# A change to a kernel

A Trainium2 kernel in raw Bass. Each change is traced through the code before it is run; then its result is given, and at the end why.

## The inputs

From the reference program:

~~~python
D_MODEL = 1024
BATCH = 1
SEQ = 1024
DEPTH = 2
CHUNK = 64
N_MIXERS = 2
N_ATT_LAYERS = (DEPTH + 1) // 2
N_RWKV_LAYERS = DEPTH // 2
N_VRES = max(N_RWKV_LAYERS - 1, 0)
ATT_HEAD_DIM = 64
ATT_Q_HEADS = D_MODEL // ATT_HEAD_DIM
ATT_KV_HEADS = 4
ATT_GROUP = ATT_Q_HEADS // ATT_KV_HEADS
ATT_Q_DIM = ATT_Q_HEADS * ATT_HEAD_DIM
ATT_KV_DIM = ATT_KV_HEADS * ATT_HEAD_DIM
ATT_WINDOW = 128
WINDOW_CHUNKS = ATT_WINDOW // CHUNK
ROPE_THETA = 10000.0
MAX_POS_OFFSET = 4096
NEG_INF = -1e30
RWKV_HEAD = 64
RWKV_HEADS = D_MODEL // RWKV_HEAD
DECAY_LORA = 64
AAA_LORA = 64
MV_LORA = 32
GATE_LORA = 128
GN_EPS = 64e-5
FFN_HIDDEN = ((-(-8 * D_MODEL // 3) + 255) // 256) * 256
EPS = 1e-6
kernel_name = 'hybrid_swa_sink_rwkv7_adaln'
~~~

The reference program's inputs, by name, type and shape:

~~~text
x: float32 [1, 1024, 1024]
c: float32 [1, 1024]
positions: int32 [1, 1024]
ada_w: float32 [2, 1024, 6144]
ada_b: float32 [2, 6144]
norm1_g: float32 [2, 1024]
norm2_g: float32 [2, 1024]
attn_w_in: float32 [1, 1024, 1536]
attn_w_out: float32 [1, 1024, 1024]
attn_q_norm: float32 [1, 64]
attn_k_norm: float32 [1, 64]
attn_sinks: float32 [1, 16]
rk_mu: float32 [1, 6, 1024]
rk_w_rkv: float32 [1, 3, 1024, 1024]
rk_w0: float32 [1, 1024]
rk_w1: float32 [1, 1024, 64]
rk_w2: float32 [1, 64, 1024]
rk_a0: float32 [1, 1024]
rk_a1: float32 [1, 1024, 64]
rk_a2: float32 [1, 64, 1024]
rk_v0: float32 [0, 1024]
rk_v1: float32 [0, 1024, 32]
rk_v2: float32 [0, 32, 1024]
rk_g1: float32 [1, 1024, 128]
rk_g2: float32 [1, 128, 1024]
rk_k_k: float32 [1, 1024]
rk_k_a: float32 [1, 1024]
rk_r_k: float32 [1, 16, 64]
rk_ln_w: float32 [1, 1024]
rk_ln_b: float32 [1, 1024]
rk_w_out: float32 [1, 1024, 1024]
ffn_w_in: float32 [2, 1024, 5632]
ffn_w_out: float32 [2, 2816, 1024]
~~~

## The kernel

This version passes the check below. Parts that the changes do not touch are left out, as marked.

~~~python
import itertools
import math
from contextlib import ExitStack
import numpy as np
import concourse.bass as bass
from concourse import mybir
F32 = mybir.dt.float32
F32R = mybir.dt.float32r
I32 = mybir.dt.int32
ALU = mybir.AluOpType
ACT = mybir.ActivationFunctionType
AX = mybir.AxisListType
P = 128
# ... lines 14 to 19 left out
HEAD = 64
# ... lines 21 to 23 left out
VDIM = 256
CHUNK = 64
# ... lines 26 to 30 left out
PAIRS = KC
LEVELS = [1, 2, 4, 8, 16, 32]
# ... lines 33 to 56 left out
C_IDENT = 0
C_ONES = C_IDENT + P
C_BLOCK = C_ONES + P
C_ROT = C_BLOCK + P
C_IDST = C_ROT + P
C_STRICT = C_IDST + CHUNK
C_CAUSAL = C_STRICT + CHUNK
C_FIRST = C_CAUSAL + CHUNK
C_LEVEL = C_FIRST + P
C_FREQ = C_LEVEL + len(LEVELS) * CHUNK
# ... lines 67 to 85 left out
square_done add_done nms_done nln_done root_done t_done n_hi n_lo mod_done mod_vec o_lo
# ... lines 87 to 95 left out
    def at(self, n):
        return self.sem, (self.base + n) * self.unit
    def passed(self, n):
        self.base += n
def build_program(nc, t):
    ctx = ExitStack()
    with ctx:
        stage = [0]
        def sb(name, shape, dt=F32, c=ctx):
            stage[0] += 1
            return c.enter_context(nc.sbuf_tensor(f"{name}_{stage[0]}", shape, dt))
# ... lines 107 to 113 left out
        for line in SIGNALS.split():
            names, _, unit = line.partition("*")
# ... lines 116 to 128 left out
        ps = ctx.enter_context(nc.psum_tensor("ps", [P, 8, HALF], F32))
# ... lines 130 to 135 left out
        def product(pe, out, w_hi, w_lo, x_hi, x_lo, kc=KC, first=True, last=True):
            for k in range(kc):
                pe.matmul(out, w_hi(k), x_hi(k), start=first and k == 0, stop=False)
                pe.matmul(out, w_hi(k), x_lo(k), start=False, stop=False)
                ins = pe.matmul(out, w_lo(k), x_hi(k), start=False, stop=last and k == kc - 1)
            return ins
# ... lines 142 to 219 left out
        def at_gaps(places, *lists):
            groups = [[] for _ in range(1 + max(max(at) for at in places))]
# ... lines 222 to 288 left out
        def projection_tiles(plan, norm_bank):
# ... lines 290 to 292 left out
            for h in range(NH):
                for p in range(3):
# ... lines 295 to 302 left out
                    if p < 2:
                        makes, lows = mix_steps(plan, h, [p + 1, 3 + p])
                        at = [2 * k for k in range(KC)]
                        pairs = [a + b for a, b in zip(makes, lows)]
                        more.append((at, pairs))
# ... lines 308 to 387 left out
        def layer_block(layer, plan, gate, first_slot=None):
            NW, AHEAD = 4, 2
# ... lines 390 to 398 left out
            with ExitStack() as c:
# ... lines 400 to 440 left out
                signals = {n: sig(n) for n in (
                    "whi wlo tile_done x_done silu_done act_mul act_hi act_done square_done add_done nms_done nln_done root_done "
                    "t_done n_hi n_lo mod_done mod_vec raw_done q_rt m2_done v_out o_lo taken taken_lora lora1_act").split()}
                whi, wlo, tile_done, x_done, silu_done, act_mul, act_hi, act_done, square_done, add_done, nms_done, nln_done, \
                    root_done, t_done, n_hi, n_lo, mod_done, mod_vec, raw_done, q_rt, m2_done, v_out, o_lo, taken, taken_lora, lora1_act = signals.values()
# ... lines 446 to 453 left out
                sc_done, masked, mx_step, nm_done = sig("sc_done"), sig("sc_masked"), sig("mx_step"), sig("nm_done")
# ... lines 455 to 475 left out
                with nc.Block() as block:
                    @block.sync
                    def _(sp):
# ... lines 479 to 515 left out
                        for step, *e in plan.order:
# ... lines 517 to 560 left out
                            if step == "part" and tiles[e[0]][0] == "rkv" and e[1] == 0 and tiles[e[0]][-1] > 1:
                                n = tiles[e[0]][-1]
                                keep(n - 2)
                                if n in (KC + 1, 4 * KC + 1):
                                    h = n // (4 * KC)
                                    i = [x[:2] for x in plan.norms].index((2, h))
                                    sp.wait_ge(*t_done.at(KC * (i + 1)))
# ... lines 568 to 582 left out
                    def _(pool):
# ... lines 584 to 591 left out
                        for step, *e in plan.order:
                            if step == "part" and e[1] == 0:
                                split(top[e[0]] + AHEAD)
                            elif step == "add":
# ... lines 596 to 601 left out
                                else:
                                    pool.wait_ge(*t_done.at(KC * max(i - 1, 0)))
# ... lines 604 to 620 left out
                    def _(act):
                        made = [ready]
                        def split(upto):
                            while made[0] < min(upto + 1, len(slots)):
                                n = made[0]
                                act.wait_ge(*w_in[n % NW].at(n // NW + 1))
                                act.activation(wh[n % NW][:, :, :], wr[n % NW][:, :, :], ACT.Copy).then_inc(*whi.up)
# ... lines 628 to 638 left out
                        def high_part(u):
# ... lines 640 to 642 left out
                            act.activation(hi[:, group_heads(u), token_tile(u)], pair_bank(u, 0), ACT.Copy).then_inc(*o_hi.up)
                        for step, *e in plan.order:
                            if step == "part":
# ... lines 646 to 653 left out
                                elif kind == "qk" and stop == KC:
# ... lines 655 to 660 left out
                                    act.activation(qraw[(n - 1) % 2][:, :], ps[:, bank, :], ACT.Copy,
                                                   scale=vec[:, V_QKG + idx:V_QKG + idx + 1]).then_inc(*raw_done.up)
                                elif kind == "rkv" and stop == KC:
# ... lines 664 to 666 left out
                                    act.activation(sg[(n - 1) % 2][:, :], ps[:, bank, :], ACT.Copy).then_inc(*taken.up)
                            elif step == "mix":
# ... lines 669 to 676 left out
                                act.activation(mixed(hi, ah, h, mix, k), tn[q % 2][:, :], ACT.Copy).then_inc(*mix_hi.up)
                            elif step == "lsplit":
                                n, = e
                                act.wait_ge(*lora_w_in[n % 2].at(n // 2 + 1))
                                act.activation(lwh[n % 2][:, :, :], lr[n % 2][:, :, :], ACT.Copy).then_inc(*lora_w_hi.up)
                            elif step == "lact":
# ... lines 683 to 685 left out
                                act.activation(lf[:, :], ps[:, 3, :], (ACT.Tanh, ACT.Copy, ACT.Sigmoid)[n % 3]).then_inc(*lora1_act.up)
                            elif step == "lora2":
# ... lines 688 to 694 left out
                                else:
                                    act.activation(af[m % 2][:, :], ps[:, 5 + m % 2, :], ACT.Copy).then_inc(*taken_lora.up)
# ... lines 697 to 721 left out
                            elif step == "apply" and e[1] < KC:
# ... lines 723 to 726 left out
                                act.wait_ge(*t_done.at(KC * i + k + 1))
# ... lines 728 to 739 left out
                            elif step == "zsplit":
                                h, k = e
                                act.activation(hi[:, k, half[h]], xt[:, k, half[h]], ACT.Copy).then_inc(*z_hi.up)
# ... lines 743 to 747 left out
                    def _(pe):
                        def chunks(x, k0, k1):
                            return lambda k: x[:, k0 + k, :]
                        def gemm(g, start, stop):
# ... lines 752 to 758 left out
                            if kind == "down":
                                if idx == 0:
                                    pe.wait_ge(*act_done.at(((n - 1 - NH * KC) // KC + 1) * FS))
                                for f, s in enumerate(use):
                                    ins = product(pe, out, lambda k: wh[s % NW][:, idx, :], lambda k: wl[s % NW][:, idx, :],
                                                  lambda k: ah[:, f, :], lambda k: al[:, f, :], kc=1, first=f == 0, last=f == FS - 1)
                            elif kind == "ada":
                                pe.wait_ge(*piece_done.at(n * KC))
                                for j in range(KC):
                                    ins = pe.matmul(out[:, j:j + 1], acc[(n - 1) % 2][:, j * P:(j + 1) * P], con[:, C_ONES:C_ONES + 1], start=True, stop=True)
                            elif kind == "v":
                                for q in range(2):
                                    tok = slice(h * HALF + (2 * idx + q) * P, h * HALF + (2 * idx + q + 1) * P)
                                    for i, s in enumerate(use):
# ... lines 773 to 775 left out
                                        ins = product(pe, out[:, q * VDIM:(q + 1) * VDIM], lambda k: hi[:, 4 * i + k, tok], lambda k: lo[:, 4 * i + k, tok],
                                                      lambda k: w_hi[:, k, :], lambda k: w_lo[:, k, :], kc=4, first=i == 0, last=i == 1)
                            else:
                                s, x = use[0] % NW, half[(3 * h + idx[0]) % 2] if kind == "rkv" else half[h]
                                for k in range(start, stop):
# ... lines 781 to 790 left out
                                    ins = product(pe, out, lambda _: wh[s][:, k, :], lambda _: wl[s][:, k, :],
                                                  lambda _: hi[:, k, x], lambda _: lo[:, k, x], kc=1, first=k == 0, last=k == KC - 1)
                            if stop == KC:
                                ins.then_inc(*tile_done.up)
# ... lines 795 to 801 left out
                        def scores(u):
# ... lines 803 to 807 left out
                            for j in range(GROUP):
                                for s, ch in ((0, 0), (1, 1), (0, 1), (1, 0)):
# ... lines 810 to 814 left out
                                    else:
                                        k = kb[rows, a, 0:CHUNK].unsqueeze(1).to_broadcast([HEAD, 2, CHUNK])
                                    ins = pe.matmul(pair_bank(u, s)[ch * CHUNK:(ch + 1) * CHUNK, j, :], q, k, start=True, stop=True)
                            ins.then_inc(*sc_done.up)
                        def turn(u):
                            pe.wait_ge(*p_done.at(u + 1))
                            for s in range(2):
                                for j in range(GROUP):
                                    ins = pe.transpose(pair_bank(u, s)[:, j, :], pb[u % 2][:, s, j, :], con[:, C_IDENT:C_IDENT + P])
                                ins.then_inc(*tp_done[s].up)
                        def values(u):
# ... lines 826 to 830 left out
                            for ch in range(2):
                                for s in range(2):
                                    kv = (2 * a + s) * HEAD
                                    v = vsh[:, p % 4, kv:kv + HEAD] if ch == 0 else vt[:, p, kv:kv + HEAD]
                                    ins = pe.matmul(pair_bank(u, 0)[s * HEAD:(s + 1) * HEAD, :, ch * CHUNK:(ch + 1) * CHUNK], v,
                                                    pt[s][:, :, ch * CHUNK:(ch + 1) * CHUNK], start=True, stop=True)
                                    if ch == 1:
                                        ins.then_inc(*pv_done[s].up)
                        for step, *e in plan.order:
# ... lines 840 to 850 left out
                            elif step == "lora1":
# ... lines 852 to 856 left out
                                product(pe, ps[:, 3, :], lambda _: lwh[0][:, k, :], lambda _: lwl[0][:, k, :], lambda _: ah[:, k % 2, :],
                                        lambda _: al[:, k % 2, :], kc=1, first=k == 0, last=k == KC - 1).then_inc(*lora_k.up)
                            elif step == "lora2":
# ... lines 860 to 865 left out
                                product(pe, ps[:, 5 + m % 2, :], lambda _: lwh[1][:, j, :], lambda _: lwl[1][:, j, :], lambda _: lh[:, :],
                                        lambda _: ll[:, :], kc=1).then_inc(*lora2_done.up)
# ... lines 868 to 876 left out
                    def _(dve):
# ... lines 878 to 910 left out
                        def rope():
                            n = [0]
                            def after(ins):
                                ins.then_inc(*ang_step.up)
# ... lines 915 to 922 left out
                            for j, quarter in enumerate((0.0, 0.25)):
                                after(dve.tensor_scalar(turns, ang, 1.0 / TWO_PI, quarter, ALU.mult, ALU.add))
# ... lines 925 to 931 left out
                                after(dve.tensor_scalar(red, red, quarter * TWO_PI, ANG_MAX, ALU.add, ALU.min))
# ... lines 933 to 949 left out
                        def maximum(u):
# ... lines 951 to 953 left out
                            if u < 2:
                                mask = con[:, C_FIRST:C_FIRST + P].unsqueeze(1).to_broadcast([P, HG, P])
                                src = pb[a].rearrange("p s j n -> p (s j) n")
                                dve.tensor_tensor(src, both_banks(u), mask, ALU.add).then_inc(*masked.up)
                                dve.wait_ge(*masked.at(u + 1))
# ... lines 959 to 967 left out
                        def weigh(u):
# ... lines 969 to 975 left out
                            dve.tensor_tensor(pv, pv, den[:, a, :].unsqueeze(2).to_broadcast([P, HG, P]), ALU.mult).then_inc(*p_done.up)
# ... lines 977 to 985 left out
                        for step, *e in plan.order:
# ... lines 987 to 1001 left out
                            elif step == "apply":
# ... lines 1003 to 1010 left out
                                if k < KC:
# ... lines 1012 to 1018 left out
                                    dve.scalar_tensor_tensor(tn[k % 2][:, :], xt[:, k, half[h]], gain[:, n * KC + k:n * KC + k + 1],
                                                             total[h][:, :], ALU.mult, ALU.mult).then_inc(*t_done.up)
# ... lines 1021 to 1079 left out
                for x in (square_done, add_done, t_done, n_hi):
# ... lines 1081 to 1087 left out
                if front:
                    for x, n in ((raw_done, 20), (q_rt, 20), (m2_done, 20), (v_out, 4), (cact_done, 1), (piece_done, plan.pieces),
                                 (ang_step, plan.angles), (red_done, 2), (trig_done, 2), (aux_done, 20), (qln_done, 20), (m1_done, 20),
                                 (q_sum, 20), (q_out, 20), (zeroed, 1), (sc_done, NU), (masked, 2), (mx_step, 2 * NU), (nm_done, NU),
                                 (exp_done, NU), (den_step, 2 * NU), (p_done, NU), (o_hi, NU)):
                        x.passed(n)
                    for x in (*tp_done, *pt_out, *pv_done):
                        x.passed(NU)
        def wkv_phase(first_slot):
            scr = t["scratch"]
            w0, w0_lo, w0_hi = first_slot
# ... lines 1099 to 1105 stand in the diff
            n_img, t_img = t["n_blocks"], t["t_blocks"]
            with ExitStack() as c:
                def st(name):
                    return sb(name, W8, c=c)
                def two(name):
                    return sb(name, [P, PAIRS, 2, CHUNK], c=c)
                rt, kt_, vt_, st_, at_ = st("r"), st("k"), [st(f"v{b}") for b in range(2)], st("decay_sig"), st("a")
                kk, rn, k2, lcum, lprev = st("kk"), st("rn"), st("k2"), st("lcum"), st("lprev")
# ... lines 1114 to 1121 stand in the diff
                nd = [sb(f"n_diag{b}", [DP, BLK * BLK], c=c) for b in range(2)]
                gk, arb = [two(f"ar_k{b}") for b in range(RING)], [st(f"r_b{b}") for b in range(RING)]
                inv = [st(f"inv_full_t{b}") for b in range(2)]
                btok, ktok = [st(f"b_tok{b}") for b in range(RING)], [st(f"k_tok{b}") for b in range(RING)]
                vtok, gt, bonus = ([st(f"{x}{b}") for b in range(n)] for x, n in (("v_tok", RING + 1), ("gate", 2), ("bonus", RING)))
                pend = [sb(f"p_end{b}", [P, PAIRS], c=c) for b in range(RING + 1)]
                state, xst, ust = st("state"), st("x_st"), st("u_st")
                yc, ysq, yn, z, bias = st("y_centred"), sq, st("y_norm"), [xt[:, :, n * CHUNK:(n + 1) * CHUNK] for n in range(NC)], st("bias")
                mean, var = sb("mean", [P, PAIRS], c=c), sb("var", [P, PAIRS], c=c)
                reset, reset_in = sb("reset", [P, HALF], c=c), sig("reset_in", 16)
                DEC = math.exp(-0.5)
                names = ("tiles_in v_in kk_done t1_done l_done mx_done rn_done ar_done bb_done kb_done bonus_done nt_done "
                         "arb_done g_out sq_done_w ss_done rt_done_w e_done eq_done pend_done v_tok b_tok k_tok v_out "
                         "b_out k_out ka_step k2_done lq_done kkn_done b_done rk_step rk_done bonus_ps g1_done g2_done "
                         "lev_mask x_done_w w_done tr_done t_done xs_done xe_done us_done ue_done s_step s_done y_done_w "
# ... lines 1137 to 1142 left out
                idst = con[:, C_IDST:C_IDST + CHUNK]
                def flat(x):
                    return x.rearrange("p a n -> p (a n)")
                def per_pair(cols):
                    return cols.unsqueeze(2).to_broadcast(W8)
                def column(v):
                    return per_pair(vec[:, v:v + PAIRS])
                def bank(b, j0=0, j1=PAIRS):
# ... lines 1151 to 1155 left out
                def quarter(b):
                    return ps[:, b, 0:QP * CHUNK].rearrange("p (a n) -> p a n", n=CHUNK)
                def image(x, h):
                    rows = x.rearrange("(a y) -> a y", a=PAIRS)[:, h * HEAD * (CHUNK + 1):h * HEAD * (CHUNK + 1) + HEAD * CHUNK]
                    return rows.rearrange("a (p n) -> p a n", n=CHUNK)
                def diagonal(x):
                    rows = x.rearrange("(b y) -> b y", b=DP)[:, 0:BLK * CHUNK]
                    return rows.rearrange("b (r n) -> b r n", n=CHUNK)[:, :, 0:BLK]
                def corner(x, size, off, rows, cols):
                    count = BLK // (2 * size)
                    y = x[:, off:off + count * 2 * size * DIAG].rearrange("p (g y) -> p g y", g=count)[:, :, 0:rows * BLK]
                    return y.rearrange("p g (r n) -> p g r n", n=BLK)[:, :, :, 0:cols]
                def periods(period):
                    def at(c):
                        return c if 0 <= c < NC else None
                    for c in range(-RING, NC + 2):
                        period(at(c + 3), at(c + 2), at(c + 1), at(c), at(c - 1), at(c - 2))
                with nc.Block() as block:
                    @block.sync
                    def _(sp):
# ... lines 1176 to 1202 left out
                        def blocks_in(ch):
# ... lines 1204 to 1206 left out
                            sp.dma_start(nd[b][:, :].rearrange("p (r n) -> p r n", n=BLK), diagonal(n_img[b])).then_inc(*nd_in.up)
                        def blocks_back(ch):
                            b = ch % 2
                            if ch == 0:
                                sp.wait_ge(*img_zero.at(8))
                            sp.wait_ge(*g["td_done"].at(ch + 1))
                            settle(sp)
                            sp.dma_start(diagonal(t_img[b, 0]), td[:, 0:BLK * BLK].rearrange("p (r n) -> p r n", n=BLK)).then_inc(*t_out.up)
# ... lines 1215 to 1221 stand in the diff
                            for h in range(2):
                                sp.dma_start(tdiag_t[b][h * HEAD:(h + 1) * HEAD, :, :], image(t_img[b, 1], h)).then_inc(*tt_in[b].up)
                        def zero_images():
                            sp.wait_ge(*g["zeros"].at(1))
                            for b in range(2):
                                for w in range(2):
# ... lines 1228 to 1251 left out
                    def _(pool):
# ... lines 1253 to 1273 left out
                        def bonus_and_bias(ch):
                            pool.wait_ge(*g["bonus_done"].at(ch + 1))
                            pool.tensor_tensor(bias[:, :, :], bonus[ch % RING][:, :, :], column(V_LNB), ALU.add).then_inc(*g["bias_done"].up)
# ... lines 1277 to 1298 left out
                    def _(act):
# ... lines 1300 to 1313 left out
                        def end_decay(ch):
                            act.wait_ge(*g["e_done"].at(2 * ch + 2))
                            act.wait_ge(*g["s_done"].at(max(ch - 3, 0)))
                            act.activation(pend[ch % (RING + 1)][:, :].unsqueeze(2), ep[:, :, CHUNK - 1:CHUNK], ACT.Copy).then_inc(*g["pend_done"].up)
                        def values_out(ch):
                            act.wait_ge(*g["v_tok"].at(ch + 1))
                            act.wait_ge(*g["chunk_used"].at(max(ch - 3, 0)))
                            act.activation(vtok[ch % (RING + 1)][:, :, :], bank(6), ACT.Copy).then_inc(*g["v_out"].up)
                        def token_out(ch, which):
                            act.wait_ge(*g[("b_tok", "k_tok")[which]].at(ch + 1))
# ... lines 1324 to 1333 stand in the diff
                        def root(ch):
                            act.wait_ge(*g["var_done"].at(ch + 1))
                            act.activation(var[:, :], var[:, :], ACT.Ln, scale=1.0 / HEAD,
                                           bias=con[:, C_GNEPS:C_GNEPS + 1]).then_inc(*g["yrt_done"].up)
                            act.wait_ge(*g["yrt_done"].at(ch + 1))
                            act.activation(var[:, :], var[:, :], ACT.Exp, scale=-0.5).then_inc(*g["yrn_done"].up)
                        def take_x(ch):
                            act.wait_ge(*g["xs_done"].at(ch + 1))
                            act.activation(xst[:, :, :], bank(6), ACT.Copy).then_inc(*g["xe_done"].up)
                        def take_u(ch):
                            act.wait_ge(*g["us_done"].at(ch + 1))
                            act.activation(ust[:, :, :], bank(6), ACT.Copy).then_inc(*g["ue_done"].up)
                        def period(w, x, d, y, zz, zp):
# ... lines 1347 to 1350 left out
                            if y is not None:
                                level(y, 0, 0), level(y, 0, 1)
                            if zz is not None:
                                take_u(zz)
                            if y is not None:
                                level(y, 1, 0), level(y, 1, 1)
                            if zz is not None:
# ... lines 1358 to 1363 stand in the diff
                                squares(w)
                            if x is not None:
                                token_out(x, 1)
                        act.wait_ge(*g["zeros"].at(1))
                        act.preload_act_table_set(LN_EXP)
                        periods(period)
                        act.wait_ge(*w0_in.at(1))
                        act.activation(w0_hi[:, :, :], w0[:, :, :], ACT.Copy).then_inc(*w0_high.up)
                    @block.tensor
                    def _(pe):
# ... lines 1374 to 1378 left out
                        def bonus_sums(ch):
                            pe.wait_ge(*g["rk_done"].at(ch + 1))
                            pe.wait_ge(*g["mx_done"].at(ch + 1))
                            pe.wait_ge(*g["yc_done"].at(max(ch - 2, 0)))
                            pe.matmul(ps[:, 7, :], con[:, C_BLOCK:C_BLOCK + P], flat(rk[:, :, :]),
                                      start=True, stop=True).then_inc(*g["bonus_ps"].up)
                        def gram(ch, n):
                            if n == 0:
                                pe.wait_ge(*g["bb_done"].at(ch + 1))
                                pe.wait_ge(*g["g_out"].at(ch))
                            else:
                                pe.wait_ge(*g["kb_done"].at(ch + 1))
                                pe.wait_ge(*g["arb_done"].at(ch + 1))
                            for j, hs in heads(0, PAIRS):
                                ins = pe.matmul(ps[hs, 4 + j // 4, (j % 4) * P:(j % 4 + 1) * P], (bdec, kdec)[n][hs, j, :],
                                                ar[ch % (RING + 1)][hs, j, :, :].rearrange("p a n -> p (a n)"), start=True, stop=True)
                            ins.then_inc(*g[("g1_done", "g2_done")[n]].up)
                        def by_token(ch, n):
                            if n == 0:
                                pe.wait_ge(*g["v_in"].at(ch + 1))
                                pe.wait_ge(*g["xe_done"].at(max(ch - 2, 0)))
                                pe.wait_ge(*g["k_out"].at(ch))
                            elif n == 1:
                                pe.wait_ge(*g["bb_done"].at(ch + 1))
                                pe.wait_ge(*g["v_out"].at(ch + 1))
                                pe.wait_ge(*g["s_step"].at(max(ch - 2, 0)))
                            else:
                                pe.wait_ge(*g["kb_done"].at(ch + 1))
                                pe.wait_ge(*g["b_out"].at(ch + 1))
                            for j, hs in heads(0, PAIRS):
# ... lines 1409 to 1440 stand in the diff
                            pe.wait_ge(*g["s_done"].at(ch))
                            pe.wait_ge(*g["k_out"].at(min(ch + 3, NC)))
                            pe.wait_ge(*g["g_out"].at(ch + 1))
                            for j, hs in heads(0, PAIRS):
                                pe.matmul(bank(6)[hs, j, :], gk[b][hs, j, 0, :], vtok[ch % (RING + 1)][hs, j, :], start=True, stop=False)
                                ins = pe.matmul(bank(6)[hs, j, :], ar[ch % (RING + 1)][hs, j, 0, :], state[hs, j, :], start=False, stop=True)
# ... lines 1447 to 1453 stand in the diff
                                ins = pe.matmul(bank(6)[hs, j, :], inv[ch % 2][hs, j, :], xst[hs, j, :], start=True, stop=True)
                            ins.then_inc(*g["us_done"].up)
                        def outputs(ch):
                            b = ch % RING
                            pe.wait_ge(*g["ue_done"].at(ch + 1))
                            pe.wait_ge(*g["mx_done"].at(min(ch + 4, NC)))
                            pe.wait_ge(*g["z1_done"].at(ch))
                            for j, hs in heads(0, PAIRS):
                                pe.matmul(bank(7)[hs, j, :], ar[ch % (RING + 1)][hs, j, 1, :], state[hs, j, :], start=True, stop=False)
                                pe.matmul(bank(7)[hs, j, :], gk[b][hs, j, 1, :], vtok[ch % (RING + 1)][hs, j, :], start=False, stop=False)
                                ins = pe.matmul(bank(7)[hs, j, :], arb[b][hs, j, :], ust[hs, j, :], start=False, stop=True)
                            ins.then_inc(*g["y_done_w"].up)
                        def state_products(ch):
                            b = ch % RING
                            for j, hs in heads(0, PAIRS):
                                pe.matmul(bank(6)[hs, j, :], ktok[b][hs, j, :], vtok[ch % (RING + 1)][hs, j, :], start=True, stop=False)
                                ins = pe.matmul(bank(6)[hs, j, :], btok[b][hs, j, :], ust[hs, j, :], start=False, stop=True)
                            ins.then_inc(*g["chunk_used"].up)
                        def by_feature(ch):
# ... lines 1473 to 1475 left out
                            for j, hs in heads(0, PAIRS):
                                ins = pe.matmul(bank(7)[hs, j, :], yn[hs, j, :], idst[hs], start=True, stop=True)
                            ins.then_inc(*g["yf_done"].up)
                        def period(w, x, d, y, zz, zp):
# ... lines 1480 to 1483 left out
                            if x is not None:
                                by_token(x, 0)
                            if y is not None:
                                level_x(y, 0), level_t(y, 0)
                            if zz is not None:
                                solve_u(zz)
                            if y is not None:
                                level_x(y, 1)
                            if zz is not None:
                                outputs(zz)
                            if x is not None:
                                gram(x, 0)
                            if zz is not None:
                                state_products(zz)
# ... lines 1498 to 1504 stand in the diff
                        periods(period)
                    @block.vector
                    def _(dve):
                        def begin(ch):
                            dve.wait_ge(*g["tiles_in"].at(3 * ch + 3))
                            dve.wait_ge(*g["kb_done"].at(ch))
# ... lines 1511 to 1520 left out
                        def decayed(ch):
                            b = ch % (RING + 1)
# ... lines 1523 to 1535 left out
                        def bonus_value(ch):
# ... lines 1537 to 1539 left out
                            dve.tensor_tensor(bonus[ch % RING][:, :, :], bank(7), vt_[ch % 2][:, :, :], ALU.mult).then_inc(*g["bonus_done"].up)
                        def grams():
                            return ps[:, 4:6, :].rearrange("p b (a s n) -> p (b a) s n", s=2, n=CHUNK)
                        def masked(out, which, mask):
                            return dve.tensor_tensor(out[:, :, :], grams()[:, :, which, :],
                                                     con[:, mask:mask + CHUNK].unsqueeze(1).to_broadcast(W8), ALU.mult)
                        def products_b(ch):
# ... lines 1547 to 1555 stand in the diff
                            b = ch % RING
                            dve.wait_ge(*g["g2_done"].at(ch + 1))
                            dve.wait_ge(*g["chunk_used"].at(max(ch - 2, 0)))
                            both = con[:, C_STRICT:C_STRICT + 2 * CHUNK].rearrange("p (s n) -> p s n", s=2)
                            dve.tensor_tensor(gk[b][:, :, :, :], grams(), both.unsqueeze(1).to_broadcast([P, PAIRS, 2, CHUNK]),
# ... lines 1561 to 1568 stand in the diff
                            ins.then_inc(*g["sub_step"].up)
                            steps[0] += 1
                            dve.wait_ge(*g["sub_step"].at(steps[0]))
                        def small_product(out, left, right, size, count):
                            y = tmp[:, 0:count * size ** 3].rearrange("p (g i n k) -> p g i n k", i=size, n=size, k=size)
                            for n in range(count):
                                ins = dve.tensor_tensor(y[:, n], left[:, n].unsqueeze(2).to_broadcast([DP, size, size, size]),
                                                        right[:, n].unsqueeze(1).to_broadcast([DP, size, size, size]), ALU.mult)
                            step(ins)
                            return dve.tensor_reduce(out, y, AX.X, ALU.add)
                        def half_doubled(size, half):
                            count = BLK // (2 * size)
                            x = xd[:, 0:count * size * size].rearrange("p (g i n) -> p g i n", g=count, n=size)
                            if half == 0:
                                return small_product(x, corner(td, size, size * BLK, size, size),
                                                     corner(td, size, 0, size, size).rearrange("p g k n -> p g n k"), size, count)
                            else:
                                return small_product(corner(td, size, size * BLK, size, size), corner(td, size, size * DIAG, size, size),
                                                     x.rearrange("p g k n -> p g n k"), size, count)
                        def invert(ch):
                            dve.wait_ge(*nd_in.at(ch + 1))
                            dve.wait_ge(*g["sub_done"].at(ch))
                            dve.wait_ge(*t_out.at(ch))
                            step(dve.tensor_tensor(td[:, 0:BLK * BLK].rearrange("p (i j) -> p i j", j=BLK),
                                                   nd[ch % 2][:, 0:BLK * BLK].rearrange("p (j i) -> p i j", i=BLK),
                                                   eye[:, 0:BLK * BLK].rearrange("p (i j) -> p i j", j=BLK), ALU.add))
                            count = BLK // 4
                            x = tmp[:, 0:2 * count].rearrange("p (g i) -> p g i", i=2)
                            for left, right, out in ((corner(td, 2, 2 * BLK + 1, 2, 1)[:, :, :, 0], corner(td, 2, BLK, 1, 1)[:, :, :, 0], corner(td, 2, 2 * BLK, 2, 1)[:, :, :, 0]),
# ... lines 1598 to 1604 stand in the diff
                            dve.wait_ge(*tt_out.at(ch))
                            dve.tensor_copy(td_t[:, :].rearrange("p (j i) -> p j i", i=BLK),
                                            td[:, 0:BLK * BLK].rearrange("p (i j) -> p j i", j=BLK)).then_inc(*g["sub_done"].up)
                        def new_state(ch):
                            b = ch % (RING + 1)
                            dve.wait_ge(*g["chunk_used"].at(ch + 1))
                            dve.tensor_tensor(state[:, :, :], bank(6), state[:, :, :], ALU.add).then_inc(*g["s_step"].up)
# ... lines 1612 to 1625 left out
                            dve.wait_ge(*g["yrn_done"].at(ch + 1))
                            dve.tensor_tensor(yn[:, :, :], yc[:, :, :], per_pair(var[:, :]), ALU.mult).then_inc(*g["ybd_done"].up)
                        def affine(ch):
                            dve.wait_ge(*g["yf_done"].at(ch + 1))
                            dve.tensor_tensor(z[ch][:, :, :], bank(7), column(V_LNW), ALU.mult).then_inc(*g["z1_done"].up)
                        def period(w, x, d, y, zz, zp):
# ... lines 1632 to 1638 stand in the diff
                                level(y, 0, 0), level(y, 0, 1)
                            if d is not None:
                                products_k(d)
                            if x is not None:
                                decayed(x)
                            if y is not None:
                                level(y, 1, 0), level(y, 1, 1)
# ... lines 1646 to 1648 left out
                                products_b(x)
                            if zz is not None:
                                new_state(zz)
                            if x is not None:
                                decayed_keys(x)
                            if w is not None:
# ... lines 1655 to 1662 stand in the diff
                                scale(zz)
                            if w is not None:
                                decay_sums(w)
                        dve.wait_ge(*g["zeros"].at(1))
                        for x in (eye, td):
                            step(dve.memset(x[:, :], 0.0))
                        step(dve.memset(eye[:, 0:BLK * DIAG].rearrange("p (g y) -> p g y", y=DIAG)[:, :, 0:1], 1.0))
# ... lines 1670 to 1677 left out
def constants():
# ... lines 1679 to 1694 left out
    for n, size in enumerate(LEVELS):
        src, dst = (r % CHUNK)[:, None], np.arange(CHUNK)[None, :]
        con[:, C_LEVEL + n * CHUNK:C_LEVEL + (n + 1) * CHUNK] = ((src // (2 * size) == dst // (2 * size))
# ... lines 1698 to 1749 left out
def kernel(**inputs):
# ... lines 1751 to 1758 left out
    t["n_blocks"] = nc.dram_tensor("n_blocks", (2, 2 * PAIRS * HEAD * (CHUNK + 1)), F32, kind="Internal").ap()
    t["t_blocks"] = nc.dram_tensor("t_blocks", (2, 2, 2 * PAIRS * HEAD * (CHUNK + 1)), F32, kind="Internal").ap()
# ... lines 1761 to 1765 left out
~~~

## The check

Each version is built for the chip and then run in the instruction-level simulator with its race detector on. The run must end, and the outputs must be finite and agree with the reference within bounds. A version can fail by a data race, a semaphore race, a deadlock, NaN or inf, wrong values, a read of memory that it has not written, or a refusal by the build. The simulator fills memory that was never written with NaN and refuses most reads of bytes that still belong to an earlier tile.

## Change 1, to the kernel above

~~~diff
--- before.py
+++ after.py
@@ -1099,7 +1099,8 @@
             w0_in, w0_high, w0_low = sig("w_in0", 16), sig("whi"), sig("wlo")
             NC = S // CHUNK
             W8 = [P, PAIRS, CHUNK]
-            RING, NL, QP = 3, 2, PAIRS // 2
+            RING, NL, QP = 3, 3, PAIRS // 2
+            NQ = 2 * NL
             BLK = CHUNK // 2 ** NL
             DP, DIAG = 2 * CHUNK // BLK * PAIRS, BLK + 1
             DSIZE = 2 * BLK * DIAG
@@ -1114,8 +1115,8 @@
                 ep, em, eq, bb, rk, sq = st("e_pos"), st("e_neg"), st("e_prev"), st("b"), st("rk"), st("kk_sq")
                 ar = [two(f"ar{b}") for b in range(RING + 1)]
                 bdec, kdec, nt = st("b_dec"), st("k_dec"), [st(f"n_t{b}") for b in range(2)]
-                ntm = [[st(f"n_t_level{l}_{b}") for b in range(2)] for l in range(NL)]
-                wx, tinv, tinv_t = [st(f"one_plus_x{l}") for l in range(NL)], st("inv"), st("inv_t")
+                ntm = [[st(f"n_t_level{l}_{b}") for b in range((2, 2, 3)[l])] for l in range(NL)]
+                wx, tinv, tinv_t = [st(f"one_plus_x{l}") for l in range(2)], st("inv"), st("inv_t")
                 tdiag, tdiag_t = [st(f"diag{b}") for b in range(2)], [st(f"diag_t{b}") for b in range(2)]
                 td, eye, tmp, xd = (sb(x, [DP, size], c=c) for x, size in (("t_diag", DSIZE), ("eye", BLK * DIAG), ("tmp", BLK ** 3 // 8), ("x_diag", BLK * BLK // 4)))
                 td_t = sb("t_diag_t", [DP, BLK * BLK], c=c)
@@ -1215,7 +1216,7 @@
                             sp.wait_ge(*g["sub_done"].at(ch + 1))
                             sp.dma_start(diagonal(t_img[b, 1]), td_t[:, :].rearrange("p (r n) -> p r n", n=BLK)).then_inc(*tt_out.up)
                             sp.wait_ge(*t_out.at(ch + 1))
-                            sp.wait_ge(*g["tr_done"].at(max(4 * ch - 6, 0)))
+                            sp.wait_ge(*g["tr_done"].at(max(NQ * (ch - 1), 0)))
                             for h in range(2):
                                 sp.dma_start(tdiag[b][h * HEAD:(h + 1) * HEAD, :, :], image(t_img[b, 0], h)).then_inc(*t_in[b].up)
                             sp.wait_ge(*tt_out.at(ch + 1))
@@ -1324,10 +1325,10 @@
                             act.activation((btok, ktok)[which][ch % RING][:, :, :], bank(6), ACT.Copy).then_inc(*g[("b_out", "k_out")[which]].up)
                         def level(ch, l, q):
                             pairs = slice(q * QP, (q + 1) * QP)
-                            act.wait_ge(*g["tr_done"].at(4 * ch + 2 * l + q + 1))
-                            if l == 0:
-                                act.activation(tinv[:, pairs, :], quarter(q), ACT.Copy)
-                            act.activation((tinv_t, inv[ch % 2])[l][:, pairs, :], quarter(2 + q), ACT.Copy).then_inc(*g["t_done"].up)
+                            act.wait_ge(*g["tr_done"].at(NQ * ch + 2 * l + q + 1))
+                            if l < NL - 1:
+                                act.activation((tinv, tdiag[ch % 2])[l][:, pairs, :], quarter(q), ACT.Copy)
+                            act.activation((tinv_t, tdiag_t[ch % 2], inv[ch % 2])[l][:, pairs, :], quarter(2 + q), ACT.Copy).then_inc(*g["t_done"].up)
                         def square(ch):
                             act.wait_ge(*g["yc_done"].at(ch + 1))
                             act.activation(ysq[:, :, :], yc[:, :, :], ACT.Square).then_inc(*g["ysq_done"].up)
@@ -1358,6 +1359,8 @@
                                 square(zz)
                             if x is not None:
                                 token_out(x, 0)
+                            if y is not None:
+                                level(y, 2, 0), level(y, 2, 1)
                             if zz is not None:
                                 root(zz)
                             if w is not None:
@@ -1409,32 +1412,33 @@
                                 ins = pe.matmul(bank(6)[hs, j, :], (vt_[ch % 2], bdec, kdec)[n][hs, j, :], idst[hs], start=True, stop=True)
                             ins.then_inc(*g[("v_tok", "b_tok", "k_tok")[n]].up)
                         def level_x(ch, l):
-                            pe.wait_ge(*g["lev_mask"].at(2 * ch + l + 1))
+                            pe.wait_ge(*g["lev_mask"].at(NL * ch + l + 1))
                             if l == 0:
                                 pe.wait_ge(*t_in[ch % 2].at(2 * (ch // 2 + 1)))
                             for q in range(2):
                                 if l == 0:
-                                    pe.wait_ge(*g["w_done"].at(4 * ch))
+                                    pe.wait_ge(*g["w_done"].at(NQ * ch))
                                 else:
-                                    pe.wait_ge(*g["t_done"].at(4 * ch + q + 1))
+                                    pe.wait_ge(*g["t_done"].at(NQ * ch + 2 * l - 2 + q + 1))
                                 for j, hs in heads(0, QP):
                                     jj = q * QP + j
-                                    ins = pe.matmul(quarter(q)[hs, j, :], ntm[l][ch % 2][hs, jj, :], (tdiag[ch % 2], tinv)[l][hs, jj, :],
+                                    ins = pe.matmul(quarter(q)[hs, j, :], ntm[l][ch % len(ntm[l])][hs, jj, :], (tdiag[ch % 2], tinv, tdiag[ch % 2])[l][hs, jj, :],
                                                     start=True, stop=True)
                                 ins.then_inc(*g["x_done_w"].up)
                         def level_t(ch, l):
-                            old = (tdiag_t[ch % 2], tinv_t)[l]
+                            old = (tdiag_t[ch % 2], tinv_t, tdiag_t[ch % 2])[l]
                             for q in range(2):
-                                pe.wait_ge(*g["w_done"].at(4 * ch + 2 * l + q + 1))
+                                pe.wait_ge(*g["w_done"].at(NQ * ch + 2 * l + q + 1))
                                 if l == 0:
                                     pe.wait_ge(*tt_in[ch % 2].at(2 * (ch // 2 + 1)))
-                                    pe.wait_ge(*g["t_done"].at(4 * ch))
+                                    pe.wait_ge(*g["t_done"].at(NQ * ch))
+                                if l < NL - 1:
                                     for j, hs in heads(0, QP):
                                         jj = q * QP + j
-                                        pe.matmul(quarter(q)[hs, j, :], old[hs, jj, :], wx[l][hs, jj, :], start=True, stop=True)
+                                        pe.matmul(quarter(q)[hs, j, :], old[hs, jj, :], wx[l % 2][hs, jj, :], start=True, stop=True)
                                 for j, hs in heads(0, QP):
                                     jj = q * QP + j
-                                    ins = pe.matmul(quarter(2 + q)[hs, j, :], wx[l][hs, jj, :], old[hs, jj, :], start=True, stop=True)
+                                    ins = pe.matmul(quarter(2 + q)[hs, j, :], wx[l % 2][hs, jj, :], old[hs, jj, :], start=True, stop=True)
                                 ins.then_inc(*g["tr_done"].up)
                         def solve_x(ch):
                             b = ch % RING
@@ -1447,7 +1451,7 @@
                             ins.then_inc(*g["xs_done"].up)
                         def solve_u(ch):
                             b = ch % RING
-                            pe.wait_ge(*g["t_done"].at(4 * (ch + 1)))
+                            pe.wait_ge(*g["t_done"].at(NQ * (ch + 1)))
                             pe.wait_ge(*g["xe_done"].at(ch + 1))
                             pe.wait_ge(*g["v_out"].at(min(ch + 4, NC)))
                             for j, hs in heads(0, PAIRS):
@@ -1498,7 +1502,15 @@
                             if y is not None:
                                 level_t(y, 1)
                             if x is not None:
-                                by_token(x, 1), bonus_sums(x), gram(x, 1), by_token(x, 2)
+                                by_token(x, 1), bonus_sums(x)
+                            if y is not None:
+                                level_x(y, 2)
+                            if x is not None:
+                                gram(x, 1)
+                            if y is not None:
+                                level_t(y, 2)
+                            if x is not None:
+                                by_token(x, 2)
                             if w is not None:
                                 norms(w)
                         pe.wait_ge(*g["zeros"].at(1))
@@ -1547,9 +1559,9 @@
                             dve.wait_ge(*g["g1_done"].at(ch + 1))
                             dve.wait_ge(*n_out.at(max(2 * ch - 2, 0)))
                             masked(nt[ch % 2], 0, C_STRICT).then_inc(*g["nt_done"].up)
-                            dve.wait_ge(*g["x_done_w"].at(max(4 * ch - 4, 0)))
                             for l in range(NL):
-                                masked(ntm[l][ch % 2], 0, C_LEVEL + (len(LEVELS) - NL + l) * CHUNK).then_inc(*g["lev_mask"].up)
+                                dve.wait_ge(*g["x_done_w"].at(max(NQ * (ch - 2) + (2 * l + 2 if l < 2 else 0), 0)))
+                                masked(ntm[l][ch % len(ntm[l])], 0, C_LEVEL + (len(LEVELS) - NL + l) * CHUNK).then_inc(*g["lev_mask"].up)
                             dve.wait_ge(*g["chunk_used"].at(max(ch - 2, 0)))
                             masked(arb[ch % RING], 1, C_CAUSAL).then_inc(*g["arb_done"].up)
                         def products_k(ch):
@@ -1561,8 +1573,8 @@
                                               ALU.mult).then_inc(*g["g_out"].up)
                         def level(ch, l, q):
                             pairs = slice(q * QP, (q + 1) * QP)
-                            dve.wait_ge(*g["x_done_w"].at(4 * ch + 2 * l + q + 1))
-                            dve.tensor_tensor(wx[l][:, pairs, :], quarter(q), idst.unsqueeze(1).to_broadcast([P, QP, CHUNK]),
+                            dve.wait_ge(*g["x_done_w"].at(NQ * ch + 2 * l + q + 1))
+                            dve.tensor_tensor(wx[l % 2][:, pairs, :], quarter(q), idst.unsqueeze(1).to_broadcast([P, QP, CHUNK]),
                                               ALU.add).then_inc(*g["w_done"].up)
                         steps = [0]
                         def step(ins):
@@ -1598,7 +1610,7 @@
                                                      (corner(td, 2, 2 * BLK, 1, 2)[:, :, 0, :], corner(td, 2, 2 * DIAG + BLK, 1, 1)[:, :, 0, :], corner(td, 2, 3 * BLK, 1, 2)[:, :, 0, :])):
                                 step(dve.tensor_tensor(x, left, right.to_broadcast([DP, count, 2]), ALU.mult))
                                 step(dve.tensor_tensor(out, out, x, ALU.add))
-                            step(half_doubled(4, 0)), step(half_doubled(4, 1))
+                            step(half_doubled(BLK // 2, 0))
                         def invert_last(ch):
                             half_doubled(BLK // 2, 1).then_inc(*g["td_done"].up)
                             dve.wait_ge(*g["td_done"].at(ch + 1))
@@ -1632,7 +1644,7 @@
                             if x is not None:
                                 bounded(x)
                             if d is not None:
-                                invert(d), step(half_doubled(BLK // 2, 0))
+                                invert(d), invert_last(d)
                             if zp is not None:
                                 affine(zp)
                             if y is not None:
@@ -1655,8 +1667,8 @@
                                 begin(w)
                             if zz is not None:
                                 variance(zz)
-                            if d is not None:
-                                invert_last(d)
+                            if y is not None:
+                                level(y, 2, 0), level(y, 2, 1)
                             if x is not None:
                                 bonus_value(x)
                             if zz is not None:
~~~

### Trace

**Step 1, the hunks in order.**
- Constants: NL 2→3, new NQ = 6, so BLK 16→8, DP 64→128, DIAG 17→9, DSIZE 544→144.
- Buffers: `ntm` has rings 2, 2, 3; `wx` stays at two; td/eye/tmp/xd/td_t/nd are reshaped.
- SP: the `tr_done` wait before the refill of `tdiag`.
- ACT `level`: destinations by l; new calls `level(y, 2, q)`.
- PE `level_x`, `level_t`, `solve_u`: counts, `wx[l % 2]`, third operands; new order at the end of the period.
- DVE `products_b`: waits per level, ring index. `level`: counts, `wx[l % 2]`. `invert`: one half-doubling of size BLK // 2. `period`: `invert_last(d)` moved up, `level(y, 2, …)` put in its old place.

**Step 2, space.** W8 is 8·64·4 = 2048 B per partition. Three extra `ntm` buffers add 6144 B. Removed: nd 2·768, td 1600, eye 800, tmp 1792, xd 192, td_t 768, together 6688 B. The total shrinks, and 128 partitions is the legal maximum.

**Step 3, does the diagonal view still select diagonal blocks?** An image has 2·8·64·65 = 66560 elements, and over DP = 128 that is 520 = 8·65 per block. A block starts 8 rows and 8 columns beyond the previous one. `[:, 0:512]` as 8×64, cut to 8 columns, is the 8×8 diagonal block. A head is 4160 = 8·520, which matches `image`. Off-diagonal cells of `t_img` come from the zeroing that `img_zero.at(8)` waits for; the body of that zeroing is left out, and the image size it must cover is unchanged.

**Step 4, the small inversion.** With BLK = 8 the sizes needed are 1, 2 and 4. Size 1 needs nothing beyond eye + N. The `for left, right, out` loop does size 2 with count = 2; its furthest slice is 26 + 72 = 98 ≤ 144. Size 4 has count = 1: tmp uses 64 of 64, xd 16 of 16, and the corners end at 104 and 108. `step(half_doubled(BLK // 2, 0))` writes xd and waits, then `invert_last` reads xd and overwrites tmp after that wait. So 8×8 blocks are finished, and `C_LEVEL + (len(LEVELS) - NL + l) * CHUNK` picks indices 3, 4, 5: sizes 8, 16, 32. The algebra is complete.

**Step 5, which buffer does each level read?** `level_x` reads tdiag, tinv, tdiag; `level_t` reads tdiag_t, tinv_t, tdiag_t. ACT writes tinv/tinv_t at l=0, tdiag/tdiag_t at l=1, and only inv at l=2, where `if l < NL - 1` also skips the quarter(q) product on PE. Each read has its writer one level before: `level_x(y, 2)` waits `t_done` at 6y+3 and 6y+4, which are ACT's level 1. `level_t(y, 2)` follows both on PE, so tdiag_t is ready too.

**Step 6, can the DMA refill of `tdiag` meet the longer use?** For ch = 2 the wait is `tr_done` 6: chunk 0 through level 2. For ch = 15 it is 84 = 6·14, through chunk 13. That covers the last PE reads and, through `t_done`, the ACT writes. For ch = 0 and 1 it is 0, on fresh slots. `t_img` is reused too: `td_done` for d follows DVE `level(d-2, 1, …)` from an earlier period, whose PE predecessors waited on t_in and tt_in. Moving `invert_last` up stays within the period, so that chain remains.

**Step 7, `ntm` rings.** Period c has x = c+2, d = c+1, y = c, zz = c-1. `products_b(2)` runs with y = 0. l=0 overwrites slot 0 after `x_done_w` 2, l=1 after 4, both chunk 0's own readers. l=2 takes slot 2 with wait 0, its first use. `products_b(3)` reuses l=2 slot 0 after 6, the end of chunk 0. Chunk 15 waits 80, 82 and 78; 78 = 6·13 finishes chunk 12, the previous owner. With two slots, l=2 would have needed `level_x(y, 2)`, which is later in the period; the third slot avoids that. `lev_mask` counts 3ch+l+1 match three increments per chunk.

**Step 8, `wx[0]` at level 2.** DVE writes it after `x_done_w` 6y+5+q. Those matmuls come after `level_t(y, 0)` on PE, and the Trainium skill's tensor-engine page says matmuls start and complete in program order. The next chunk's level 0 waits on `level_x(y+1, 0)`, issued after `level_t(y, 2)`. Both overwrites are ordered. `inv[y % 2]` is likewise written after `tr_done`, far behind `solve_u(y-2)`.

**Step 9, PSUM banks 0–3.** Bank q: `level_x` writes, DVE reads, `level_t` writes after `w_done`, ACT reads, and the next `level_x` waits for that `t_done`. After level 2 ACT does not read bank q, and the next chunk waits `w_done` 6ch, so DVE is finished. Bank 2+q: level 0 waits `t_done` 6ch; levels 1 and 2 are covered by the `level_x` wait before them. The q halves lie in different banks, so the collision rule of the Trainium skill's PSUM page is respected in the printed code.

**Step 10, can the new order deadlock?** PE tail: by_token(x,1), bonus_sums(x), level_x(y,2), gram(x,1), level_t(y,2), by_token(x,2), norms(w).
- DVE `level(y, 2)` needs PE past bonus_sums. The next DVE call, `bonus_value(x)`, needs the same point, so nothing later on DVE is required.
- `level_x(y, 2)` needs ACT level 1, which is earlier on ACT and needs only `level_t(y, 1)`.
- `level_t(y, 2)` stands behind gram(x,1), which waits `kb_done` x+1 and `arb_done` x+1. `begin(w)`, before level 2 on DVE, already waits `kb_done.at(w)` with w = x+1; `arb_done` comes from `products_b(x)`.
- ACT `level(y, 2)` then proceeds. `token_out(x, 0)`, needed by by_token(x,2), is before it; `root(zz)`, needed by DVE `scale`, is after it, and DVE has passed `variance` by then.
- SP's `tr_done` 6(d-1) concerns chunk zz, finished in the previous period.

No cycle appears. The producer of `kb_done` is left out, but its position relative to `begin(w)` bounds it.

**Step 11, first and last trips.** At c = -1, `invert(0)` and `invert_last(0)` wait sub_done 0, t_out 0 and tt_out 0. At c = 15, x, d and w are None, and `level(15, 2)` runs without the gram between. At c = 16 `solve_u(15)` waits `t_done` 96 = 6·16. In this phase each counter has one incrementing engine, so no wait for this phase's work is met by a foreign increment.

**Step 12, weighing.** No fault was found. The riskiest new access is ACT's write into `tdiag`/`tdiag_t` at level 1 against the DMA refill, closed by `sp.wait_ge(*g["tr_done"].at(max(NQ * (ch - 1), 0)))`. The remaining risk is in left-out lines that may use BLK, NL or the timing of `td_done`. The forecast is a pass.

Verdict before the run: it passes the check (chance of passing: 85 in 100).

### Result

The version passed the check. It also gave the right result on a Trainium2 chip.

## Why change 1 passed

A near version deadlocked:

~~~text
DeadlockException: Deadlock detected!
simulate(): machine quiescent with 56 timeline(s) still parked — deadlock:
  core 0 I-14355: parked on SemWait { wait: SyncWait { sync_type: semaphore, id: 149, ant_name: Some("pt_out0_or_wkv_k2_done"), wait_mode: sem_ge_imm, wait_value: Some(22), wait_reg: None }, receive_overhead_ns: 0 }
  core 0 I-14871: parked on SemWait { wait: SyncWait { sync_type: semaphore, id: 103, ant_name: Some("m2_done_or_wkv_l_done"), wait_mode: sem_ge_imm, wait_value: Some(26), wait_reg: None }, receive_overhead_ns: 35 }
[cut]
~~~

From that version to this one:

~~~diff
--- before.py
+++ after.py
@@ -1116,5 +1116,5 @@
                 ar = [two(f"ar{b}") for b in range(RING + 1)]
                 bdec, kdec, nt = st("b_dec"), st("k_dec"), [st(f"n_t{b}") for b in range(2)]
-                ntm = [[st(f"n_t_level{l}_{b}") for b in range(2)] for l in range(NL)]
+                ntm = [[st(f"n_t_level{l}_{b}") for b in range((2, 2, 3)[l])] for l in range(NL)]
                 wx, tinv, tinv_t = [st(f"one_plus_x{l}") for l in range(2)], st("inv"), st("inv_t")
                 tdiag, tdiag_t = [st(f"diag{b}") for b in range(2)], [st(f"diag_t{b}") for b in range(2)]
@@ -1423,5 +1423,5 @@
                                 for j, hs in heads(0, QP):
                                     jj = q * QP + j
-                                    ins = pe.matmul(quarter(q)[hs, j, :], ntm[l][ch % 2][hs, jj, :], (tdiag[ch % 2], tinv, tdiag[ch % 2])[l][hs, jj, :],
+                                    ins = pe.matmul(quarter(q)[hs, j, :], ntm[l][ch % len(ntm[l])][hs, jj, :], (tdiag[ch % 2], tinv, tdiag[ch % 2])[l][hs, jj, :],
                                                     start=True, stop=True)
                                 ins.then_inc(*g["x_done_w"].up)
@@ -1560,7 +1560,7 @@
                             dve.wait_ge(*n_out.at(max(2 * ch - 2, 0)))
                             masked(nt[ch % 2], 0, C_STRICT).then_inc(*g["nt_done"].up)
-                            dve.wait_ge(*g["x_done_w"].at(max(NQ * (ch - 1), 0)))
                             for l in range(NL):
-                                masked(ntm[l][ch % 2], 0, C_LEVEL + (len(LEVELS) - NL + l) * CHUNK).then_inc(*g["lev_mask"].up)
+                                dve.wait_ge(*g["x_done_w"].at(max(NQ * (ch - 2) + (2 * l + 2 if l < 2 else 0), 0)))
+                                masked(ntm[l][ch % len(ntm[l])], 0, C_LEVEL + (len(LEVELS) - NL + l) * CHUNK).then_inc(*g["lev_mask"].up)
                             dve.wait_ge(*g["chunk_used"].at(max(ch - 2, 0)))
                             masked(arb[ch % RING], 1, C_CAUSAL).then_inc(*g["arb_done"].up)
~~~

It could most easily have broken at the reuse of `ntm[2]`. PE runs `level_x(y, 2)` only after `by_token(x, 1)`, with x = y + 2, and that call waits on `s_step` at x - 2. `new_state(zz)` raises `s_step`, and it stands after `products_b(x)` on DVE.

The near version waited `max(NQ * (ch - 1), 0)` before all three masks. For chunk 3 that is 12, which includes `level_x(1, 2)`. PE in turn needs `s_step` 1 from `new_state(0)`, which is behind DVE's wait, so a cycle closes. This comes from the code. The message reports parked waits on k2_done and l_done, likely downstream; its printed part does not name `x_done_w`.

`dve.wait_ge(*g["x_done_w"].at(max(NQ * (ch - 2) + (2 * l + 2 if l < 2 else 0), 0)))` asks 8, 10 and 6 for chunk 3. Counts 8 and 10 come from `level_x(1, 0)` and `level_x(1, 1)`, both ahead of `by_token(3, 1)`. Count 6 ends chunk 0, the last owner of slot 0 in the three-slot ring.

In the kernel before the change, `4 * ch - 4` covered just two levels, both issued ahead of `by_token(x, 1)`.

The trace in hindsight. The forecast was right. Step 7 decided it: the third `ntm` slot lets level 2 wait on chunk ch - 3, and the trace said two slots would have needed the later `level_x(y, 2)`. It did not follow that to the `s_step` wait which closes the cycle. The counts 80, 82 and 78, the 6144 and 6688 bytes, and the slice ends 98, 104 and 108 recount correctly. Step 3 rested on the left-out zeroing body and step 10 on the left-out producer of `kb_done`. The passing run settles both doubts, and the correct result on the chip agrees.

To carry over. When a level is added to a software pipeline and issued late in the period, check each buffer-reuse wait against the consumer's new place: if that consumer sits behind something the waiting engine produces later, a cycle closes and has to be broken, as here by another slot in the ring and a wait that goes back to the older owner.
